# A change to a kernel

A Trainium2 kernel in raw Bass. Each change is traced through the code before it is run; then its result is given, and at the end why.

## The inputs

From the reference program:

~~~python
D_MODEL = 1024
BATCH = 1
SEQ = 512
DEPTH = 2
CTX_LEN = 256
GRID_W = 64
EPS = 1e-6
FOURIER_GROUPS = 4
FOURIER_GD = 64
FOURIER_W = FOURIER_GROUPS * FOURIER_GD
ATT_HEADS = 8
ATT_KV_HEADS = 2
ATT_GROUP = ATT_HEADS // ATT_KV_HEADS
HEAD_DIM = 64
ATT_W = ATT_HEADS * HEAD_DIM
ATT_KV_W = ATT_KV_HEADS * HEAD_DIM
HG_HEADS = 4
HG_DK = 64
HG_DV = 64
HG_W = HG_HEADS * HG_DK
MIX_W = FOURIER_W + ATT_W + HG_W
OFF_FOURIER = 0
OFF_Q = OFF_FOURIER + FOURIER_W
OFF_K = OFF_Q + ATT_W
OFF_V = OFF_K + ATT_KV_W
OFF_FF = OFF_V + ATT_KV_W
OFF_FB = OFF_FF + HG_W
OFF_I = OFF_FB + HG_W
OFF_HQ = OFF_I + HG_W
OFF_G = OFF_HQ + HG_W
PROJ_W = OFF_G + HG_W
D_FF = -(-8 * D_MODEL // (3 * 256)) * 256
ROPE_THETA = 10000.0
Q_BLOCK = 128
HG_CHUNK = 64
N_EVEN = (DEPTH + 1) // 2
N_ODD = DEPTH // 2
D_FF_2 = 2816
NORM_EPS = 1e-6
ATTN_HEADS = 8
ATTN_WIDTH = ATTN_HEADS * HEAD_DIM
ROT_DIM = HEAD_DIM // 4
ROPE_THETA_2 = 500000.0
MOBA_BLOCK = 256
MOBA_TOPK = 3
MOBA_Q_CHUNK = 32
def setup_inputs(seed=0):
    out = dict(first_inputs(seed))
    for name, value in second_inputs(seed + 1).items():
        if name != "x":
            out[name + "_2"] = value
    return out
def setup_inputs(seed=0):
    import zlib
    import numpy as np
    out = dict(_drawn_inputs(seed))
    spreads = {}
    factors = {'q_norm': 8.0,
     'k_norm': 8.0,
     'hg_norm': 4.688,
     'lru_gate_a_b_2': 39.458,
     'lru_gate_x_b_2': 8.0}
    for name, (base, spread) in spreads.items():
        noise = np.random.default_rng([zlib.crc32(name.encode()), seed]).standard_normal(out[name].shape)
        drawn = base * np.exp(spread * noise) if base else spread * noise
        out[name] = __import__('jax').numpy.asarray(drawn.astype(out[name].dtype))
    for name, factor in factors.items():
        out[name] = (out[name] * factor).astype(out[name].dtype)
    return out
~~~

## The kernel

This version passes the check below. Parts that the changes do not touch are left out, as marked.

~~~python
import numpy as np
import concourse.bass as bass
from concourse import mybir
F32 = mybir.dt.float32
F32R = mybir.dt.float32r
U8 = mybir.dt.uint8
ALU = mybir.AluOpType
ACT = mybir.ActivationFunctionType
AX_X = mybir.AxisListType.X
P = 128
D = 1024
NC = D // P
SEQ, CTX = 512, 256
TOK = SEQ + CTX
BANK = 512
DEPTH = 2
HD = 64
# ... lines 18 to 23 left out
UF, UQ, UK, UV, UFF, UFB, UI, UHQ, UG, UN = 0, 2, 6, 7, 8, 10, 12, 14, 16, 18
LEVELS = 7
SCALE = HD ** -0.5
# ... lines 27 to 30 left out
    at, n = {}, 0
# ... lines 32 to 36 left out
        at[name] = n
# ... lines 38 to 41 left out
    at, n = {}, 0
# ... lines 43 to 69 left out
    at, n, wide = {}, 1, wide_starts()
    for i in range(N_PANELS):
        at[i] = []
# ... lines 73 to 86 left out
    at[first] = [n for n in at[first] if n != first + 2]
# ... lines 88 to 107 left out
class Signal:
    def __init__(self, sem, by=1):
        self.sem, self.by, self.n, self.at, self.final = sem, by, 0, {}, False
    def up(self, instruction, *keys):
        instruction.then_inc(self.sem, self.by)
        self.n += self.by
        for key in keys:
            self.at[key] = self.n
    def mark(self, *keys):
        for key in keys:
# ... lines 118 to 130 left out
def program(nc, xT, cvec, cols, panels, ada_panels, w_four, lru_gates, mats, rope1, rope2, dft_x, dft_c, masks,
# ... lines 132 to 171 left out
    M = keep.take("M", [P, mats.shape[1], P])
# ... lines 173 to 181 left out
    one = keep.take("one", [P, 1])
# ... lines 183 to 188 left out
    PS = nc.psum_tensor("PS", [P, 8, BANK], F32).__enter__()
    ONES, EYE, BO, RQ, D0, D1, R0, R1, R2, DC, DS = (M[:, j, :] for j in range(11))
# ... lines 191 to 194 left out
    for l in range(DEPTH):
# ... lines 196 to 201 left out
        b["ada"] = [shelf.take(f"ada_win{s}_{l}", [P, NC, 2 * P]) for s in range(2)]
# ... lines 203 to 205 left out
        b["KK"] = [shelf.take(f"KK{kv}_{l}", [P, TOK]) for kv in range(2)]
# ... lines 207 to 211 left out
        b["QN"] = [shelf.take(f"QN{s}_{l}", [P, TOK if l < DEPTH - 1 else SEQ]) for s in range(2)]
# ... lines 213 to 223 left out
        b["at_ada"] = [shelf.take(f"ada_at{s}_{l}", [P, NC, 2 * P]) for s in range(2)]
        shelf = Shelf(top)
        for k in ("F", "QP"):
            b[k] = [shelf.take(f"{k}{d}_{l}", [P, 2, TOK]) for d in range(2)]
# ... lines 228 to 230 left out
        b["S"] = [shelf.take(f"S{d}_{l}", [P, NT, 2, HD]) for d in range(2)]
        b["MK"] = shelf.take(f"MK_{l}", [P, 2, LEVELS, HD], U8)
        b["tot"] = [{h: shelf.take(f"tot{d}{h}_{l}", [P, 2, TOK // h]) for h in (2 << i for i in range(LEVELS))}
# ... lines 234 to 243 left out
    def ffn_buffers(name, at, n, order=("XH", "XL", "HH", "HL")):
        shelf = Shelf(at)
        b = {k: shelf.take(f"{k}_{name}", [P, NC, n], F32R) for k in order}
# ... lines 247 to 254 left out
    for l in range(DEPTH):
        for name in (f"a{l}", f"b{l}"):
            shelf = Shelf(second)
            b = {"Y": shelf.take(f"Y_{name}", [P, NC, SEQ])}
            for k in ("HH", "XH", "XL", "HL"):
                b[k] = shelf.take(f"{k}_{name}", [P, NC, SEQ], F32R)
            b["GA"] = shelf.take(f"GA_{name}", [P, SEQ])
            ffn[name] = b
        more = (4, 8)[l]
        low, high = Shelf(second), Shelf(second + 4 * tile)
        U, V2 = low.take(f"U2_{l}", [P, 2 * NC, SEQ]), high.take(f"U2b_{l}", [P, more, SEQ])
# ... lines 266 to 272 left out
        if l:
            b["y"] = [high.take(f"y{s}_{l}", [P, SEQ]) for s in range(2)]
# ... lines 275 to 290 left out
    def emit(te, ac, ve, gp, sp):
# ... lines 292 to 294 left out
        def wait_bank(b):
            if b in emptied:
                signal, key = emptied[b]
                te.wait_ge(*signal[key])
# ... lines 299 to 382 left out
        def te_product(to, s, j, k, XH, XL, cols, last, first=0):
# ... lines 384 to 387 left out
        def te_wide(name, stage, n, XH, XL, evac, before, place, beside=None):
# ... lines 389 to 429 left out
        def te_late(name, nk, XH, XL, ready, evac, before, begun=0, lead=2):
# ... lines 431 to 928 left out
                        V.up(ve.tensor_copy(b["U"][:, 2 * at + m, SEQ:TOK], PS[:, 2 + j, 0:CTX]), (name, "c", m))
# ... lines 930 to 932 left out
        def te_head_mean(name, N, sq=0, to=6):
            te.wait_ge(*A[(name, "hsq")])
            for a in range(0, N, BANK):
                wait_bank(to + a // BANK)
                t = te.matmul(PS[:, to + a // BANK, 0:min(N, a + BANK) - a], BO, SQ[sq][:, a:min(N, a + BANK)],
                              start=True, stop=True)
                bank(to + a // BANK, A, name, "log")
# ... lines 940 to 949 left out
        def te_head_spread(name, b, N):
            te.wait_ge(*V[(name[0], "inverse")])
            for a in range(0, N, BANK):
                wait_bank(6 + a // BANK)
                t = te.matmul(PS[:, 6 + a // BANK, 0:min(N, a + BANK) - a], b["heads"][0:32, 32:],
                              b["RR"][0:32, a:min(N, a + BANK)], start=True, stop=True)
                bank(6 + a // BANK, V, name, "hn")
# ... lines 957 to 960 left out
        def te_rotate(name, rotate, src, N, step="rot"):
            wait_bank(6)
            wait_bank(7)
            for a in range(0, N, BANK):
                t = te.matmul(PS[:, 6 + a // BANK, 0:min(N, a + BANK) - a], rotate, src[:, a:min(N, a + BANK)],
# ... lines 966 to 986 left out
        def rows(h):
            return slice(h * HD, (h + 1) * HD)
        def te_attend(name, b, tiles, Q, K, Vt, kv_ready, prep, panels=None, banks=range(4), between=None):
# ... lines 990 to 994 left out
            def scores(g):
# ... lines 996 to 1001 left out
                for a in range(0, nk, BANK):
                    for h in range(2):
                        m = te.matmul(PS[:, 2 * h + a // BANK, 0:min(BANK, nk - a)], Q(c, h, q0),
                                      K(c, h, k0 + a, min(BANK, nk - a)), start=True, stop=True)
# ... lines 1006 to 1038 left out
            def values(g):
# ... lines 1040 to 1056 left out
                for h in range(2):
                    m = te.matmul(PS[rows(h), to, P:2 * P], b["rinv"][g % 2][:, h:h + 1].broadcast_to([P, HD]), EYE,
# ... lines 1059 to 1080 left out
        def ac_attend(name, b, tiles, scale, other=None, panels=None):
# ... lines 1082 to 1125 left out
        def ve_attend(name, b, tiles, dest, mask, scale, prep, other=None, panels=None):
# ... lines 1127 to 1185 left out
        class AxialQueries:
# ... lines 1187 to 1189 left out
            def te(self, c, s, to):
                a, e = self.parts[s]
                wait_bank(to)
                T.up(te.matmul(PS[:, to, 0:e - a], self.b["RG"][:], self.b["U"][:, UQ + c, a:e], start=True, stop=True),
# ... lines 1194 to 1210 left out
        def head_sources(l):
            return [(mix1[l]["U"][:, UK, :], TOK)] + [(mix1[l]["U"][:, UQ + c, :], TOK if l == 0 else SEQ)
                                                      for c in range(4)]
        def rotated_queries(l, c):
            b, name, N = mix1[l], f"at{l}", TOK if l == 0 else SEQ
            q = b["U"][:, UQ + c, 0:N]
# ... lines 1217 to 1233 left out
        def te_fourier(l):
# ... lines 1235 to 1245 left out
            def squares(x):
                src, n = heads[x]
                te.wait_ge(*A[(at, "square", x)])
                if x == 0:
                    for a in range(0, n, BANK):
                        wait_bank(6 + a // BANK)
                        t = te.matmul(PS[0:32, 6 + a // BANK, 0:min(n, a + BANK) - a], b["heads"][:, 0:32],
                                      SQ[0][:, a:min(n, a + BANK)], start=True, stop=True)
                        bank(6 + a // BANK, A, at, "roots")
# ... lines 1255 to 1313 left out
        def ac_fourier(l):
# ... lines 1315 to 1337 left out
            A.up(ac.activation(by_tile(b["rq"][:], n), by_tile(PS[:, 3, 0:4 * NT * 2], n), ACT.Sqrt, bias=eps[:],
                               scale=1.0 / HD), (at, "query roots"))
            if l == 0:
                features(5)
            ac_turned((at, "v"), lambda j: b["VT"][:, j, :], NT)
        def ve_fourier(l):
            b, name, at = mix1[l], f"fo{l}", f"at{l}"
            k = (at, "k")
            def tokens(a, n, fc):
                ve.wait_ge(*T[(name, "dft", a, fc)])
                if a:
                    ve.wait_ge(*T[(name, "w", 0, 1)])
                V.up(ve.tensor_copy(b["Z"][:, fc, 0:n], PS[:, fc, 0:n]), (name, "z", a, fc))
            def weighted(a, n, m):
                ve.wait_ge(*T[(name, "w", a, m)])
                V.up(ve.tensor_copy(b["U"][:, UF + m, a:a + n], PS[:, 2 + m, 0:n]), (name, "u", a, m))
            def rotated_keys(kv):
                ve_rotate_sin((at, "kv", kv), b["KK"][kv][:], b["tab"][:, 1, :], TOK)
            def plain_keys(kv):
                key = (at, "kv", kv)
                ve.wait_ge(*T[(key, "plain")])
                if kv:
                    ve.wait_ge(*V.now())
                ve_rotate_cos(key, b["KK"][kv][:], flat(6, TOK), b["tab"][:, 0, :], TOK)
            V.up(ve.tensor_scalar(b["RG"][:], RQ, col("q_norm", l), None, ALU.mult))
            ve.wait_ge(*A[(at, "roots")])
            for a in range(0, TOK, 2 * P):
                V.up(ve.reciprocal(b["RR"][0:32, a:a + 2 * P], b["RR"][0:32, a:a + 2 * P]), (at, "inverse"))
            ve.wait_ge(*table_landed[name])
            V.up(ve.tensor_scalar(b["CG"][:], b["tab"][:, 0, :], col("q_norm", l), None, ALU.mult), (at, "CG"))
            ve.wait_ge(*A[(at, "query roots")])
            rq = by_tile(b["rq"][:], (TOK if l == 0 else SEQ) // P)
            V.up(ve.reciprocal(rq, rq))
            ve.wait_ge(*V.now())
            for sign, by in enumerate((SCALE, -SCALE)):
                V.up(ve.tensor_scalar(by_tile(b["qs"][:, sign, :], (TOK if l == 0 else SEQ) // P), rq, by, None, ALU.mult),
                     (at, "scales"))
            tokens(0, SEQ, 0)
            ve_head_normed(k, b["kn"][:], b["U"][:, UK, :], TOK, col("k_norm", l))
            tokens(0, SEQ, 1)
            rotated_keys(0)
            weighted(0, SEQ, 0)
            plain_keys(0)
            weighted(0, SEQ, 1)
            rotated_keys(1)
            if l == 0:
                tokens(SEQ, CTX, 0)
            plain_keys(1)
            if l == 0:
                tokens(SEQ, CTX, 1)
            queries = AxialQueries(l)
            for s in range(len(queries.parts)):
                queries.ve(0, s, 6 + s)
            if l == 0:
                weighted(SEQ, CTX, 0)
                weighted(SEQ, CTX, 1)
        def gp_attention1(l):
            for c in range(1, 4):
                rotated_queries(l, c)
        def te_attention1(l):
            b, name = mix1[l], f"at{l}"
            fence(te, f"fo{l}")
            te_attend(name, b, attention1_tiles(l), lambda c, h, q0: b["U"][rows(h), UQ + c, q0:q0 + P],
                      lambda c, h, k0, n: b["KK"][c // 2][rows(h), k0:k0 + n],
                      lambda c, h, kt: b["VT"][:, kt, rows(c // 2)], None, AxialQueries(l),
                      MOD // 2 if l == 0 else None)
        def ac_attention1(l):
            fence(ac, f"fo{l}")
            ac_attend(f"at{l}", mix1[l], attention1_tiles(l), score_scale(l, 0), None, MOD // 2 if l == 0 else None)
        def ve_attention1(l):
            b, name = mix1[l], f"at{l}"
            fence(ve, f"fo{l}")
            ve_attend(name, b, attention1_tiles(l), lambda c, q0: b["U"][:, UQ + c, q0:q0 + P], None,
                      score_scale(l, 1), AxialQueries(l), None, MOD // 2 if l == 0 else None)
        UNITS = 2 * LEVELS
        def halves(ap, h):
            return ap.rearrange("p f (b t) -> p f b t", t=2 * h)
        def sides(d, h):
            return (slice(h, 2 * h), slice(0, h)) if d == 0 else (slice(0, h), slice(h, 2 * h))
        def visits(d):
            c, x = list(range(NX, NT)), list(range(NX))
            return c + x if d == 0 else c[::-1] + x[::-1]
        def level_of(u):
            return u % 2, 1 << (u // 2)
# ... lines 1422 to 1428 stand in the diff
            if l == 0:
                return slice(1, 2) if g else slice(0, 1)
            return None if g else slice(0, 2)
        def totals(l, d, h):
            b = mix1[l]
            return b["F"][d][:] if h == 1 else b["tot"][d][h][:]
        def raise_queries(eng, l, u, f):
            b, N = mix1[l], TOK if l == 0 else SEQ
            d, h = level_of(u)
            late, early = sides(d, h)
            q = halves(b["QP"][d][:, f, 0:N], h)[:, :, :, late]
            by = totals(l, d, h)[:, f, 0:N // h].rearrange("p f (b t) -> p f b t", t=2)[:, :, :, d:d + 1]
            return eng.tensor_tensor(q, q, by.broadcast_to([P, f.stop - f.start, N // (2 * h), h]), ALU.mult)
        def raise_keys(eng, l, u):
            d, h = level_of(u)
            late, early = sides(d, h)
            k = halves(mix1[l]["U"][:, UFF + 2 * d:UFF + 2 * d + 2, :], h)[:, :, :, early]
            by = totals(l, d, h).rearrange("p f (b t) -> p f b t", t=2)[:, :, :, 1 - d:2 - d]
            return eng.tensor_tensor(k, k, by.broadcast_to([P, 2, TOK // (2 * h), h]), ALU.mult)
        def keys_ready(l, d):
            return V[(f"hg{l}", "k", d)] if l else A[(f"hg{l}", "sk", d)]
        def gp_hgrn(l):
            b, name, U, N = mix1[l], f"hg{l}", mix1[l]["U"], TOK if l == 0 else SEQ
            fence(gp, f"at{l}")
            table_landed.up(gp.dma_start(b["MK"][:], masks), name)
            G.up(gp.memset(b["att"][:], 0.0), (name, "zeros"))
            gp.wait_ge(*V[(name, "sum of keys")])
            for u in range(UNITS):
                gp.wait_ge(*T[(name, "level", u, len(hgrn_groups(l)) - 1)])
                if u >= 2:
                    gp.wait_ge(*V[(name, "tot", level_of(u))])
                    gp.wait_ge(*G[(name, "raised", u - 2)])
                t = raise_keys(gp, l, u)
                f = own_features(l, 1)
                if f:
                    t = raise_queries(gp, l, u, f)
                G.up(t, (name, "raised", u))
        def te_hgrn(l):
            b, name, U, N = mix1[l], f"hg{l}", mix1[l]["U"], TOK if l == 0 else SEQ
            groups = hgrn_groups(l)
            fence(te, f"at{l}")
            def turn_values(g):
                to = 6 + g % 2
                wait_bank(to)
                for x in range(4):
                    j = 2 * g + x // 2
                    t = te.transpose(PS[:, to, x * P:(x + 1) * P], U[:, UI + x % 2, j * P:(j + 1) * P], EYE)
                T.up(t, (name, "v", g))
                bank(to, A, name, "v", g)
            def self_products(fc):
                if fc == 0:
                    te.wait_ge(*V[(name, "kq")])
                for a in range(0, N, BANK):
                    to = self_bank(l, fc) + a // BANK
                    wait_bank(to)
                    t = te.matmul(PS[:, to, 0:min(N, a + BANK) - a], BO, b["KQ"][:, fc, a:min(N, a + BANK)],
                                  start=True, stop=True)
                    bank(to, V, name, "self", fc)
                T.up(t, (name, "self", fc))
            def level(u):
                d, h = level_of(u)
                late, early = sides(d, h)
                if u < 2:
                    te.wait_ge(*V[(name, "QP", d)])
                    te.wait_ge(*keys_ready(l, d))
                else:
                    te.wait_ge(*G[(name, "raised", u - 2)])
                    te.wait_ge(*V[(name, "raised", u - 2)])
                for g, (c0, c1) in enumerate(groups):
                    for hh in range(2):
                        wait_bank(level_bank(u, g, hh))
                    for x in range(2 * (c1 - c0)):
# ... lines 1501 to 1510 stand in the diff
                    for hh in range(2):
                        bank(level_bank(u, g, hh), A if h == HD else V, name, "pred", u, g, hh)
            def turn_keys(d):
                te.wait_ge(*G[(name, "raised", UNITS - 2 + d)])
                for g in range(3):
                    to = key_banks(d)[g]
                    wait_bank(to)
                    for x in range(4):
                        j = 2 * g + x // 2
                        t = te.transpose(PS[:, to, x * P:(x + 1) * P], U[:, UFF + 2 * d + x % 2, j * P:(j + 1) * P], EYE)
                    T.up(t, (name, "keys", d, g))
                    bank(to, A, name, "kt", d, g)
            def increments(d):
                te.wait_ge(*A[(name, "kt", d, 2)])
                for to in increment_banks(d):
                    wait_bank(to)
                for i, j in enumerate(visits(d)[:-1]):
                    for f in range(2):
                        at = (i % 4) * P + f * HD
                        for hh in range(2):
                            r = slice(hh * HD, (hh + 1) * HD)
                            cut = slice(f * P + hh * HD, f * P + (hh + 1) * HD)
                            t = te.matmul(PS[r, increment_banks(d)[i // 4], at:at + HD], KT_of(b, d)[:, j, cut],
                                          b["hVT"][:, j, cut], start=True, stop=True)
                T.up(t, (name, "inc", d))
                for to in increment_banks(d):
                    bank(to, V, name, "S", d)
            opened = set()
            def into(j, f, hh):
                to = 4 + 2 * f + j // 4
                first = (to, hh) not in opened
                opened.add((to, hh))
                return PS[hh * HD:(hh + 1) * HD, to, (j % 4) * P:(j % 4 + 1) * P], first
            def outputs():
                te.wait_ge(*V[(name, "preds")])
                te.wait_ge(*A[(name, "preds")])
                for to in range(4, 8):
                    wait_bank(to)
                for j in range(N // P):
                    for f in range(2):
                        for hh in range(2):
                            to, first = into(j, f, hh)
                            t = te.matmul(to, b["hVT"][:, j, f * P + hh * HD:f * P + (hh + 1) * HD],
                                          b["att"][:, hh, 2 * j + f, :], start=first, stop=False, skip_group_check=True)
                T.up(t, (name, "outputs"))
            def state_outputs(d):
                te.wait_ge(*V[(name, "S", d)])
                te.wait_ge(*V[(name, "raised", UNITS - 2 + d)])
                for j in range(N // P):
                    i = visits(d).index(j)
                    for f in range(2):
                        for hh in range(2):
                            if i:
                                r = slice(hh * HD, (hh + 1) * HD)
                                to, first = into(j, f, hh)
# ... lines 1566 to 1575 stand in the diff
            for d in range(2):
                turn_keys(d)
                increments(d)
            outputs()
            for d in range(2):
                state_outputs(d)
            for to in range(4, 8):
                bank(to, V, name, "o", 1)
        def increment_banks(d):
            return ((3, 0), (1, 2))[d]
        def key_banks(d):
            return ((0, 1, 2), (1, 2, 6))[d]
        def KT_of(b, d):
            return b["F"][d][:].rearrange("p a n -> p (a n)").rearrange("p (j n) -> p j n", n=2 * P)
        def ac_hgrn(l):
            b, name, U, N = mix1[l], f"hg{l}", mix1[l]["U"], TOK if l == 0 else SEQ
            fence(ac, f"at{l}")
            if l:
                ac.wait_ge(*V[(name, "lb")])
                A.up(ac.activation(b["lb"][:], b["lb"][:], ACT.Sigmoid), (name, "lb"))
            for d in range(2):
                z = U[:, UFF + 2 * d:UFF + 2 * d + 2, :]
                A.up(ac.activation(b["F"][d][:], z, ACT.Sigmoid), (name, "sg", d))
                ac.wait_ge(*A.now())
                A.up(ac.activation(z, z, ACT.Sigmoid, scale=-1.0), (name, "sk", d))
            for g in range(3):
                ac.wait_ge(*T[(name, "v", g)])
                A.up(ac.activation(b["hVT"][:, 2 * g:2 * g + 2, :],
                                   PS[:, 6 + g % 2, :].rearrange("p (a n) -> p a n", a=2), ACT.Copy), (name, "v", g))
            for fc in range(2):
                A.up(ac.activation(U[:, UG + fc, 0:N], U[:, UG + fc, 0:N], ACT.Silu), (name, "g", fc))
            ac.wait_ge(*T[(name, "self", 1)])
            for k in (3, 4, 5) if l else (4, 5):
                ac_out_half(l, k)
            if l:
                for q in SPLITS[FIRST["wo1"]]:
                    ac_split(q)
            for u in (UNITS - 2, UNITS - 1):
                late, early = sides(*level_of(u))
                for g, (c0, c1) in enumerate(hgrn_groups(l)):
# ... lines 1616 to 1623 stand in the diff
                for g in range(3):
                    ac.wait_ge(*T[(name, "keys", d, g)])
                    A.up(ac.activation(KT_of(b, d)[:, 2 * g:2 * g + 2, :],
                                       PS[:, key_banks(d)[g], :].rearrange("p (a n) -> p a n", a=2), ACT.Copy),
                         (name, "kt", d, g))
                if d and l == 0:
                    ac.wait_ge(*T[(name, "inc", 0)])
                    for k in (0, 1):
                        ac_out_half(l, k)
            ac.wait_ge(*T[(name, "inc", 0 if l else 1)])
            for k in (0, 1, 2) if l else (2, 3):
                ac_out_half(l, k)
            ac_table(ACT.Ln)
            for fc in range(2):
                ac.wait_ge(*V[(name, "o", fc)])
                A.up(ac.activation(SQ[fc][:, 0:N], U[:, UI + fc, 0:N], ACT.Square), ((name, "o", fc), "hsq"))
            for fc, dst in enumerate((RS, SS)):
                ac.wait_ge(*T[((name, "o", fc), "hms")])
                A.up(ac.activation(dst[:, 0:N], flat(4 + 2 * fc, N), ACT.Ln, bias=eps[:]), ((name, "o", fc), "log"))
            for fc, dst in enumerate((RS, SS)):
                ac.wait_ge(*A[((name, "o", fc), "log")])
                A.up(ac.activation(dst[:, 0:N], dst[:, 0:N], ACT.Exp, scale=-0.5), ((name, "o", fc), "hrt"))
        def ve_hgrn(l):
            b, name, U, N = mix1[l], f"hg{l}", mix1[l]["U"], TOK if l == 0 else SEQ
            groups = hgrn_groups(l)
            fence(ve, f"at{l}")
            lb, oml, MK = b["lb"], b["oml"], b["MK"]
            if l:
                d01 = col("lb", 0, 8).rearrange("p (d l f) -> p d l f", d=2, l=2)
                V.up(ve.tensor_tensor(lb[:], d01[:, :, 1, :], d01[:, :, 0, :], ALU.subtract), (name, "lb"))
                ve.wait_ge(*A[(name, "lb")])
                V.up(ve.tensor_scalar(oml[:], lb[:], -1.0, 1.0, ALU.mult, ALU.add))
                ve.wait_ge(*V.now())
            for d in range(2):
                F = b["F"][d]
                ve.wait_ge(*A[(name, "sg", d)])
                if l:
                    for fc in range(2):
                        V.up(ve.tensor_scalar(F[:, fc, :], F[:, fc, :], oml[:, d, fc:fc + 1], lb[:, d, fc:fc + 1],
                                              ALU.mult, ALU.add))
                    ve.wait_ge(*A[(name, "sk", d)])
                    for fc in range(2):
                        k = U[:, UFF + 2 * d + fc, :]
                        V.up(ve.tensor_scalar(k, k, oml[:, d, fc:fc + 1], None, ALU.mult), (name, "k", d))
                    ve.wait_ge(*V.now())
                V.up(ve.tensor_tensor(b["QP"][d][:, :, 0:N], U[:, UHQ:UHQ + 2, 0:N], F[:, :, 0:N], ALU.mult),
                     (name, "QP", d))
            for d in range(2):
                ve.wait_ge(*keys_ready(l, d))
            V.up(ve.tensor_tensor(b["KQ"][:, :, 0:N], U[:, UFF:UFF + 2, 0:N], U[:, UFB:UFB + 2, 0:N], ALU.add),
                 (name, "sum of keys"))
            def block_totals(h):
                for d in range(2):
                    parts = totals(l, d, h).rearrange("p f (b t) -> p f b t", t=2)
                    if h > 1:
                        ve.wait_ge(*V[(name, "tot", (d, h))])
                    V.up(ve.tensor_tensor(b["tot"][d][2 * h][:].unsqueeze(3), parts[:, :, :, 0:1], parts[:, :, :, 1:2],
                                          ALU.mult), (name, "tot", (d, 2 * h)))
            def raised(u):
                d, h = level_of(u)
                ve.wait_ge(*T[(name, "level", u, len(groups) - 1)])
                if u >= 2:
                    ve.wait_ge(*V[(name, "tot", (d, h))])
                    ve.wait_ge(*V[(name, "raised", u - 2)])
                else:
                    ve.wait_ge(*V[(name, "QP", d)])
                V.up(raise_queries(ve, l, u, own_features(l, 0)), (name, "raised", u))
            def preds(u):
                d, h = level_of(u)
                late, early = sides(d, h)
                for g, (c0, c1) in enumerate(groups):
                    n = 2 * (c1 - c0)
                    ve.wait_ge(*T[(name, "level", u, g)])
                    for hh in range(2):
                        if u:
                            ve.wait_ge(*V[(name, "pred", u - 1, g, hh)])
# ... lines 1700 to 1706 stand in the diff
                ve.wait_ge(*T[(name, "v", 2)])
                V.up(ve.scalar_tensor_tensor(U[:, UI + fc, 0:N], flat(self_bank(l, fc), N), float(HD), U[:, UI + fc, 0:N],
                                             ALU.mult, ALU.mult), (name, "self", fc))
            def states(d):
                S = b["S"][d]
                ve.wait_ge(*T[(name, "inc", d)])
                for i, j in enumerate(visits(d)[:-1]):
                    new = PS[:, increment_banks(d)[i // 4], (i % 4) * P:(i % 4 + 1) * P].rearrange("p (f e) -> p f e", f=2)
                    if i == 0:
                        V.up(ve.tensor_copy(S[:, 1], new), (name, "S", d))
                    else:
                        ve.wait_ge(*V.now())
                        for f in range(2):
                            t = ve.scalar_tensor_tensor(S[:, i + 1, f, :], S[:, i, f, :], b["tot"][d][P][:, f, j:j + 1],
                                                        new[:, f, :], ALU.mult, ALU.add)
                        V.up(t, (name, "S", d))
            ve.wait_ge(*G[(name, "zeros")])
            ve.wait_ge(*table_landed[name])
            for u in range(UNITS):
                raised(u)
                if u == 1:
                    block_totals(1)
                if u < UNITS - 2:
                    preds(u)
                if u == 2:
                    ve.wait_ge(*V[(name, "sum of keys")])
                    V.up(ve.tensor_tensor(b["KQ"][:, :, 0:N], b["KQ"][:, :, 0:N], U[:, UHQ:UHQ + 2, 0:N], ALU.mult),
                         (name, "kq"))
                if u % 2 and u < UNITS - 1:
                    block_totals(2 << u // 2)
                if u == 5:
                    self_terms(0)
                    self_terms(1)
                if l and u == 8:
                    for q in SPLITS[FIRST["wo1"]]:
                        ve_split(q)
            for d in range(2):
                states(d)
            for k in range(4):
                if l and k < 3:
                    ve.wait_ge(*T[(name, "inc", 1)])
                else:
                    ve.wait_ge(*T[(name, "outputs")])
                ve_out_half(l, k)
            ve.wait_ge(*T[(name, "out", 1)])
            for fc in range(2):
                ve.wait_ge(*V[(name, "self", fc)])
                V.up(ve.tensor_tensor(U[:, UI + fc, 0:N], flat(4 + 2 * fc, N), U[:, UI + fc, 0:N], ALU.add),
                     (name, "o", fc))
            for k in (4, 5):
                ve_out_half(l, k)
            for fc in range(2):
                key, o = (name, "o", fc), U[:, UI + fc, 0:N]
                ve.wait_ge(*A[(key, "hrt")])
                V.up(ve.scalar_tensor_tensor(o, o, col("hg_norm", l), (RS, SS)[fc][:, 0:N], ALU.mult, ALU.mult))
                ve.wait_ge(*V.now())
                ve.wait_ge(*A[(name, "g", fc)])
                V.up(ve.tensor_tensor(U[:, 6 + fc, 0:N], o, U[:, UG + fc, 0:N], ALU.mult), (name, "mixed", fc))
                if fc:
                    ve_out_half(l, 6)
        def ve_square_sum(name, key, u, n, first=False):
            ve.wait_ge(*A[key])
            if not first:
                ve.wait_ge(*V.now())
            V.up(ve.tensor_tensor(SS[:, 0:n], SS[:, 0:n], SQ[u][:, 0:n], ALU.add), (name, "SS"), key + ("added",))
        def ve_add_to_x(name, l, g_col, m, j, ctx):
            ve.wait_ge(*B[(name, m)])
            for a, b, q in spans(ctx):
                t = ve.scalar_tensor_tensor(X[:, m, a:b], PS[:, 2 * q + j, 0:b - a], mod[:, l, m + g_col, q:q + 1],
                                            X[:, m, a:b], ALU.mult, ALU.add)
            V.up(t, (name, "x", m))
        def rows_begun(l):
            return 4 if l else 2
        def out_bank(l, m):
            return m if l and m < 4 else m % 2
        def te_out1(l):
            b, name, ctx = mix1[l], f"wo{l}", l == 0
            N = TOK if ctx else SEQ
            def products(m, k):
                s, to, cut = slot_of(FIRST[name] + m // 2), out_bank(l, m), slice(m % 2 * P, (m % 2 + 1) * P)
# ... lines 1787 to 1981 left out
        def ac_boundary(before, producer, result, stage, high, store=None):
# ... lines 1983 to 2262 left out
                V.up(ve.tensor_tensor(b["U"][chunk_of(l, m)], PS[:, (place if l else place_two)(m), :], RN[:],
                                      ALU.mult), (name, "u", m))
# ... lines 2265 to 2409 left out
                V.up(ve.tensor_tensor(b["U"][c + 12], b["lru_r"][:, c, :], b["U"][c + 16], ALU.mult),
                     ("lru", c, "out"))
# ... lines 2412 to 2419 left out
                G.up(gp.tensor_tensor(SQ[0][:, 0:SEQ], b["U"][i], b["tab"][:, 0, :], ALU.mult))
                gp.wait_ge(*G.now())
                gp.wait_ge(*V[("mo", "sin", i)])
                G.up(gp.tensor_tensor(b["U"][i], (SQ[1], SS)[i % 2][:, 0:SEQ], SQ[0][:, 0:SEQ], ALU.add),
                     ("mo", "rotated", i))
                if i >= 4:
                    G.mark(("mo", i - 4, "QR"))
        def te_moba():
            b = mix2[0]
            te_attend("mo", b, moba_tiles, lambda c, h, q0: b["U"][c][rows(h), q0:q0 + P],
                      lambda c, h, k0, n: b["U"][4 + c][rows(h), k0:k0 + n],
                      lambda c, h, kt: b["VT"][:, kt, c * P + h * HD:c * P + (h + 1) * HD],
# ... lines 2432 to 2522 left out
                    V.up(ve.tensor_tensor(mix2[0]["U"][result_chunk(0, m)][:, cols], PS[:, late_bank(m, h), cols],
                                          begun(m)[:, cols], ALU.add), (name, "x", m, h))
# ... lines 2525 to 2666 left out
    emit(*(Counter() for _ in range(5)))
# ... lines 2668 to 2674 left out
def attend_buffers(shelf, tag, n_keys):
    b = {}
    for k, n in (("PB", n_keys), ("nmax", 1)):
        b[k] = [shelf.take(f"{k}{s}_{tag}", [P, n]) for s in range(2)]
    b["PT"] = [[shelf.take(f"PT{s}{h}_{tag}", [P, n_keys]) for h in range(2)] for s in range(2)]
    b["RB"] = [shelf.take(f"RB{s}_{tag}", [P, 3 * P]) for s in range(2)]
    for k in ("rsum", "rinv"):
        b[k] = [shelf.take(f"{k}{s}_{tag}", [P, 2]) for s in range(2)]
    return b
def rotation(pairs, heads=2, source=None):
    m = np.zeros((P, P), np.float32)
    for h in range(heads):
        base = (source if source is not None else h) * HD
        for first, w in pairs:
            for j in range(first, first + w):
                m[base + j + w, h * HD + j] = -1
                m[base + j, h * HD + j + w] = 1
    return m
def block_diagonal(a):
    m = np.zeros((P, P), np.float32)
    m[:HD, :HD] = m[HD:, HD:] = a
    return m
def tables():
    f = np.float32
    d = np.arange(HD)
    ang = 2 * np.pi * ((d[:, None] * d[None, :]) % HD) / HD
    axial = [(0, 16), (32, 16)]
    copy = [np.zeros((P, P), f) for _ in range(2)]
    for kv in range(2):
        for h in range(2):
            copy[kv][kv * HD + d, h * HD + d] = 1
    mats = np.stack([
        np.full((P, P), 1 / D, f), np.eye(P, dtype=f), block_diagonal(np.full((HD, HD), 1 / HD, f)),
# ... lines 2708 to 2726 left out
    for h in range(2):
        for part in range(2):
            rope2[h * HD + part * 8:h * HD + part * 8 + 8, 0] = np.cos(a2)
            rope2[h * HD + part * 8:h * HD + part * 8 + 8, 1] = np.sin(a2)
    masks = np.zeros((P, 2, LEVELS, HD), np.uint8)
    s, t = np.arange(P)[:, None], np.arange(HD)[None, :]
    for lv in range(LEVELS):
        h = P >> (lv + 1)
        same = s // (2 * h) == t // h
# ... lines 2736 to 2738 left out
    for h in range(2):
        head_rows[h * HD:(h + 1) * HD, h] = 1 / HD
        head_rows[h, 32 + h * HD:32 + (h + 1) * HD] = 1
    causal = np.where(np.arange(P)[None, :] <= np.arange(P)[:, None], 0, NEG).astype(f)
    return dict(mats=mats, rope1=rope1, rope2=rope2, dft_x=dft(SEQ), dft_c=dft(CTX), masks=masks, causal=causal,
                head_rows=head_rows,
                head_mask=np.concatenate([np.repeat(np.eye(2, dtype=f), HD, 0), np.tile(np.eye(32, 2, dtype=f), (4, 1))], 1))
# ... lines 2746 to 2756 left out
    both = np.concatenate([gate.reshape(D, DFF // P, P), up.reshape(D, DFF // P, P)], 2).reshape(D, 2 * DFF)
    both = column_panels(both)
    out, at = [], 0
# ... lines 2760 to 2763 left out
def lay_out(a):
# ... lines 2765 to 2769 left out
    two = lambda v: np.concatenate([v, v], -1)
# ... lines 2771 to 2780 left out
    for l in range(DEPTH):
        parts += ffn_panels(a["ffn1_w_gate_2"][l], a["ffn1_w_up_2"][l], a["ffn1_w_down_2"][l])
        w_in, w_out = (a["ab_w_in_2"][0], a["ab_w_out_2"][0]) if l == 0 else (a["c_w_in_2"][0], a["c_w_out_2"][0])
        if l == 0:
            w_in = np.concatenate([w_in[:, 3 * BANK:], w_in[:, :3 * BANK]], 1)
            w_out = np.concatenate([w_out[BANK:], w_out[:BANK]], 0)
# ... lines 2787 to 2793 left out
    for g, w in enumerate((a["lru_gate_a_w_2"][0], a["lru_gate_x_w_2"][0])):
        for h in range(8):
            r = slice((h % 2) * HD, (h % 2 + 1) * HD)
# ... lines 2797 to 2811 left out
~~~

## The check

Each version is built for the chip and then run in the instruction-level simulator with its race detector on. The run must end, and the outputs must be finite and agree with the reference within bounds. A version can fail by a data race, a semaphore race, a deadlock, NaN or inf, wrong values, a read of memory that it has not written, or a refusal by the build. The simulator fills memory that was never written with NaN and refuses most reads of bytes that still belong to an earlier tile.

## Change 1, to the kernel above

~~~diff
--- before.py
+++ after.py
@@ -1422,7 +1422,9 @@
         def hgrn_groups(l):
             return [(0, 4), (4, 6)] if l == 0 else [(0, 4)]
         def level_bank(u, g, hh):
-            return 4 * (u % 2) + 2 * g + hh
+            return 4 * (u % 2) + (2 if g else hh)
+        def level_at(g, hh):
+            return BANK // 2 * hh if g else 0
         def self_bank(l, fc):
             return 2 * fc if l == 0 else 2 + fc
         def own_features(l, g):
@@ -1501,10 +1503,10 @@
                         j, f = c0 + x // 2, x % 2
                         for hh in range(2):
                             r = slice(hh * HD, (hh + 1) * HD)
-                            to = level_bank(u, g, hh)
+                            to, at = level_bank(u, g, hh), level_at(g, hh) + x * HD
                             queries = b["QP"][d][r, f, j * P:(j + 1) * P].rearrange("p (b t) -> p b t", t=2 * h)
                             keys = early if h == HD else slice(0, P)
-                            t = te.matmul(PS[keys, to, x * HD:(x + 1) * HD],
+                            t = te.matmul(PS[keys, to, at:at + HD],
                                           U[r, UFF + 2 * d + f, j * P + keys.start:j * P + keys.stop],
                                           queries[:, :, late], start=True, stop=True)
                     T.up(t, (name, "level", u, g))
@@ -1566,10 +1568,18 @@
                                 t = te.matmul(to, b["S"][d][r, i, f, :], b["QP"][d][r, f, j * P:(j + 1) * P],
                                               start=False, stop=d == 1, skip_group_check=True)
                 T.up(t, (name, "out", d))
+            def dense(to, n):
+                wait_bank(to)
+                for _ in range(n):
+                    te.matmul(PS[:, to, :], BO, U[:, UQ, 0:SEQ], start=True, stop=True)
             for g in range(3):
                 turn_values(g)
+                if g == 1:
+                    dense(5, 4)
             for u in range(UNITS):
                 level(u)
+                if u < 5:
+                    dense(7, 2)
                 if u == 5:
                     self_products(0)
                     self_products(1)
@@ -1616,8 +1626,9 @@
                     ac.wait_ge(*T[(name, "level", u, g)])
                     for hh in range(2):
                         ac.wait_ge(*V[(name, "pred", UNITS - 3, g, hh)])
+                        at = level_at(g, hh)
                         A.up(ac.activation(b["att"][early, hh, 2 * c0:2 * c1, late],
-                                           PS[early, level_bank(u, g, hh), 0:2 * (c1 - c0) * HD].rearrange(
+                                           PS[early, level_bank(u, g, hh), at:at + 2 * (c1 - c0) * HD].rearrange(
                                                "p (c t) -> p c t", t=HD), ACT.Copy),
                              (name, "pred", u, g, hh), (name, "preds"))
             for d in range(2):
@@ -1700,7 +1711,7 @@
                         at = b["att"][:, hh, 2 * c0:2 * c1, :].rearrange("p c (b t) -> p c b t", t=2 * h)
                         mask = MK[:, d, LEVELS - 1 - u // 2, :].rearrange("p (b t) -> p b t", t=h).unsqueeze(1)
                         V.up(ve.copy_predicated(at[:, :, :, late], mask.broadcast_to([P, n, HD // h, h]),
-                                                PS[:, level_bank(u, g, hh), 0:n * HD].rearrange("p (c b t) -> p c b t", c=n, t=h)),
+                                                PS[:, level_bank(u, g, hh), level_at(g, hh):level_at(g, hh) + n * HD].rearrange("p (c b t) -> p c b t", c=n, t=h)),
                              (name, "pred", u, g, hh), (name, "preds"))
             def self_terms(fc):
                 ve.wait_ge(*T[(name, "self", fc)])
~~~

### Trace

1. The diff, hunk by hunk.
- Hunk 1: `level_bank` for group 1 becomes `4 * (u % 2) + 2` for both heads. The new `level_at(g, hh)` is 256·hh for g = 1, else 0.
- Hunk 2: `level(u)` writes `PS[keys, to, at:at + HD]` with `at = level_at(g, hh) + x * HD`.
- Hunk 3: the new `dense(to, n)` issues n unsignalled matmuls of `BO` with `U[:, UQ, 0:SEQ]` over a whole bank. It is called as `dense(5, 4)` after `turn_values(1)` and `dense(7, 2)` after `level(0)` to `level(4)`.
- Hunk 4: the ScalarE copies for u = 12, 13 read from column `at`.
- Hunk 5: `preds` reads from column `level_at(g, hh)`.

2. Banks and columns. At l = 0, groups are (0, 4) and (4, 6). Group 0 keeps banks 0, 1 (even u) and 4, 5 (odd u), x = 0..7, columns 0..512. Group 1 has x = 0..3: hh = 0 at columns 0..256, hh = 1 at 256..512, both in bank 2 (even u) or bank 6 (odd u). The last write starts at 256 + 192 = 448 and ends at 512, inside the bank. In `preds`, n = 4 and n·HD = 256, so the reads are 0..256 and 256..512, matching the writes; the ScalarE copy has `2 * (c1 - c0) * HD` = 256 likewise. At l = 1 only g = 0 exists and the addresses are unchanged.

3. Does `start=True` in a shared bank spoil the other head? The Trainium skill, "PSUM — Partial Sum Buffer", states that a first matmul clears written-bits over the bank, not data. Every level matmul is `start=True, stop=True`, so nothing accumulates and the values survive.

4. Emptying of the shared bank. `bank(level_bank(u, g, hh), ..., "pred", u, g, hh)` is called for hh = 0 and then hh = 1 on one bank. The body of `bank` is left out; `wait_bank` shows one entry `emptied[b]` per bank. The hh = 1 read follows the hh = 0 read on VectorE and carries the higher count, so an entry for hh = 1 is the stricter wait at `level(u + 2)`. For u = 12, 13 both reads are on ScalarE in the same order. No second engine reads the bank alongside.

5. Do the two heads' matmuls collide in one bank? With `r = slice(hh * HD, (hh + 1) * HD)`, both operands of hh = 0 start at partition 0 with 64 rows, and those of hh = 1 at partition 64. The Trainium skill, "TensorE: Matmul & The Clock Gate", states that the row of the tile position follows the operands' start partition and that matmuls in distinct row groups run concurrently. So hh = 0 and hh = 1 are different row tiles. For u = 0, g = 1, x = 0 the inner loop issues `PS[0:128, 2, 0:64]` from rows 0..63 and at once `PS[0:128, 2, 256:320]` from rows 64..127. Both use the same `keys`, hence the same quadrants. No wait stands between them: the waits precede the x loop and `T.up` follows it. The PSUM page of the Trainium skill states that different row tiles may not access one bank at the same time, that software must synchronise them, and that two such writes of one tiling mode into one bank and quadrant raise the collision error at four or more columns; these write 64. Queue order does not separate them.

6. Does the passing code contradict step 5? The old formula `2 * g + hh` gave each head its own bank, and `scores` uses `2 * h + a // BANK`. `state_outputs` shares a bank between row tiles, but writes partitions `hh * HD:(hh + 1) * HD`, different quadrants. `increments` reads all 128 rows. The pair in step 5 is new: same bank, same quadrants. It recurs for all 14 values of u at l = 0, in banks 2 and 6. This is a PSUM bank conflict on every schedule.

7. `dense(5, 4)`, met earlier. Operands: `BO` [128, 128] and `U[:, UQ, 0:512]` are SBUF fp32, and the output is 512 fp32, one bank. Chunk UQ = 2 was written by `ve_attend` before `fence(te, f"at{l}")`; the fence body is left out. `wait_bank(5)` precedes the writes. The next use of bank 5 is `level(1)`, hh = 1, a TensorE overwrite. Its reader `preds(1)` waits on `T[(name, "level", 1, 0)]`, an increment on a later matmul, which completes after the dense ones. `turn_values` occupies banks 6, 7, 6 only, so ScalarE's copies do not meet bank 5.

8. `dense(7, 2)`. Bank 7 was last registered by `turn_values(1)` to `A[(name, "v", 1)]`, and `wait_bank(7)` waits for that copy. ScalarE issues it after `T[(name, "v", 1)]`, raised earlier on TensorE, so no cycle forms. At l = 0 the levels now use banks 0, 1, 2, 4, 5, 6 and `self_bank` gives 0, 1 and 2, 3. At l = 1 the levels use 0, 1, 4, 5 and the self products 2, 3. Bank 7 is next written by `outputs`: at l = 0, j = 4, 5 with f = 1 gives 4 + 2 + 1 = 7, first write `start=first`, so the bits left by dense are cleared per quadrant pair. At l = 1 bank 7 is untouched there, and `flat(6, 512)` covers bank 6 alone.

9. Later writers of `U[:, UQ]`. The printed lines write chunks 6 to 17 in this phase, not chunk 2. `ac_out_half` reads or writes unseen buffers; its body is left out, and its first call follows `T[(name, "self", 1)]`, issued after the last dense at u = 4. `ve_out_half` follows `"inc"` or `"outputs"`.

10. Self products at l = 0 after u = 5: bank 2 waits on `("pred", 4, 1, 1)`, which VectorE issues before `self_terms` and after `"kq"` at u = 2. Bank 3 now has an older entry, already met. `level(6)` waits on banks 0, 1, 2 for `"self"`. `turn_keys(0)` on bank 2 waits for ScalarE's `("pred", 12, 1, 1)`, issued after `T` level 12. All of these can be met, and semaphore counts are unchanged since dense increments nothing.

11. Weighing. Addresses, values and waits hold, and the dense matmuls are fenced by `wait_bank` and later increments. The fault shown by the printed lines is step 5: two row tiles writing bank 2 on the same quadrants with nothing between them, first at l = 0, u = 0, group 1. Whether the builder refuses it earlier is not shown. The forecast is a PSUM bank conflict, reported as a data race.

Verdict before the run: it fails with a data race (chance of passing: 30 in 100).

### Result

The version failed with a data race.

~~~text
PsumBankConflict: PSUM bank conflict (core 0): PE WRITE(PS) and the earlier PE WRITE(PS) both use PSUM bank 2, partitions 0-31, and nothing orders them: the earlier instruction is PE instruction #2071 and engine PE is only synchronized with PE instructions through #2042. PSUM collision: two Tensor Engine matmuls from different row tiles (stationary operands at SBUF partitions 0 and 64, tiling mode 64x128) write the same PSUM bank quadrant (partitions 0-127 and 0-127) without ordering. The PE array runs different row tiles of one tiling mode concurrently; on trn2 this is NRT error 1004 (PSUM_COLLISION) at 4 or more fp32 columns per matmul and silently wrong sums at 1-2 columns.
Prior Instruction I-3924 :  PE Matmult wait:S[scalar_wrote]>=188 out=[dt.float32@PS_set+1024:[[4096, 128], [1, 64]]] in=[dt.float32@QP0_0_123_set+513:[[1536, 64], [2, 64]], dt.float32@U_0_80_set+6656:[[13824, 64], [1, 128]]] start_tensor_calc=True stop_tensor_calc=True tile_size=(64, 128) tile_position=(0, 0) 
Current Instruction I-3925 :  PE Matmult out=[dt.float32@PS_set+1280:[[4096, 128], [1, 64]]] in=[dt.float32@QP0_0_123_set+98817:[[1536, 64], [2, 64]], dt.float32@U_0_80_set+891392:[[13824, 64], [1, 128]]] start_tensor_calc=True stop_tensor_calc=True tile_size=(64, 128) tile_position=(64, 0) 
~~~

## Trying a fix

Step 5 found this fault. I-3924 and I-3925 are the hh = 0 and hh = 1 matmuls of group 1, x = 0: offsets 1024 and 1280 are columns 0 and 256 of bank 2, at tile positions (0, 0) and (64, 0). A repair must order the row tiles, retaining the shared bank that frees bank 7.

~~~diff
--- before.py
+++ after.py
@@ -1500,14 +1500,18 @@
                     for hh in range(2):
                         wait_bank(level_bank(u, g, hh))
-                    for x in range(2 * (c1 - c0)):
+                    n = 2 * (c1 - c0)
+                    for i in range(2 * n):
+                        x, hh = (i % n, i // n) if g else (i // 2, i % 2)
+                        if g and i == n:
+                            T.up(t)
+                            te.wait_ge(*T.now())
                         j, f = c0 + x // 2, x % 2
-                        for hh in range(2):
-                            r = slice(hh * HD, (hh + 1) * HD)
-                            to, at = level_bank(u, g, hh), level_at(g, hh) + x * HD
-                            queries = b["QP"][d][r, f, j * P:(j + 1) * P].rearrange("p (b t) -> p b t", t=2 * h)
-                            keys = early if h == HD else slice(0, P)
-                            t = te.matmul(PS[keys, to, at:at + HD],
-                                          U[r, UFF + 2 * d + f, j * P + keys.start:j * P + keys.stop],
-                                          queries[:, :, late], start=True, stop=True)
+                        r = slice(hh * HD, (hh + 1) * HD)
+                        to, at = level_bank(u, g, hh), level_at(g, hh) + x * HD
+                        queries = b["QP"][d][r, f, j * P:(j + 1) * P].rearrange("p (b t) -> p b t", t=2 * h)
+                        keys = early if h == HD else slice(0, P)
+                        t = te.matmul(PS[keys, to, at:at + HD],
+                                      U[r, UFF + 2 * d + f, j * P + keys.start:j * P + keys.stop],
+                                      queries[:, :, late], start=True, stop=True)
                     T.up(t, (name, "level", u, g))
                     for hh in range(2):
~~~

Group 1 issues its four hh = 0 matmuls, raises T on the fourth and waits for that count before the four of hh = 1, so the row tiles no longer meet in bank 2 or 6. Readers still wait for the last matmul. T gains 14 increments, all at l = 0, and its keys follow the count. The wait is on an earlier matmul, so no cycle forms. The main risk is a dense matmul fault that the first message hid, in banks 5 or 7. Chance of passing: 80 in 100.

The patched version passed the check.

The run confirms that `te.wait_ge(*T.now())` between the heads orders group 1's row tiles; the patched version was not run on a chip. The patch cures the fault and keeps the packing and both dense calls. It gives up the overlap of the two heads' matmuls in group 1 and their interleaved issue. Group 0 keeps its order, because its heads have separate banks. No run tested the dense hunks alone.

## Why change 1 failed

The deciding rule is in the message and in the Trainium skill, "PSUM — Partial Sum Buffer": software has to order row tiles of one tiling mode that write one bank and quadrant, and disjoint columns do not help. Before the change, `2 * g + hh` protected the same loop by giving each head its own bank. A chip would be harmed: at 64 columns, message and skill both give error 1004 (not run on hardware).

The trace in hindsight. Step 5 decided it, naming the pair reported. Step 6 holds: the pair recurs for all 14 values of u at l = 0, on four shared quadrants, and on two at u = 12, 13, where `keys = early`. Steps 4, 7 and 9 rested on left-out bodies (`bank`, `fence`, `ac_out_half`), and said so. Step 9's range is too wide: in this phase the printed lines write chunks 6 to 13, 16 and 17 and only read 14 and 15; its conclusion about chunk 2 is untouched. The result settles step 11's doubt: the build did not refuse. The patched version keeps `dense(5, 4)` and `dense(7, 2)` at both layers and passed with them, so no second fault showed.

To carry over. When matmul outputs are packed into one PSUM bank at different columns, compare the start partitions of their operands: matmuls from different row tiles of one tiling mode that write the same bank and quadrant need separate banks, separate quadrants, or a wait or an explicit drain between them.
